# A change to a kernel

A Trainium2 kernel in raw Bass. Each change is traced through the code before it is run; then its result is given, and at the end why.

## The inputs

From the reference program:

~~~python
D_MODEL = 1024
BATCH = 1
SEQ = 128
DEPTH = 2
DEC_BATCH = 1
DEC_SEQ = 512
PAST_LEN = 128
GRID_W = 64
Q_BLOCK = 128
ROPE_BASE = 10000.0
NORM_EPS = 1e-6
HA = 4
DA = 64
HB = 4
NOPE = 64
ROPE_B = 32
VB = 128
Q_LORA = 192
KV_LORA = 128
HC = 8
NC = 64
W_LORA = 64
A_LORA = 64
G_LORA = 128
WKV_LN_EPS = 64e-5
WKV_DECAY_SCALE = 0.606531
HD = 8
PD = 64
G_SSM = 2
NS = 64
CHUNK = 128
D_INNER = HD * PD
CONV_CH = D_INNER + 2 * G_SSM * NS
F_FF = 2816
A_COLS = 3 * HA * 2 * DA
B_COLS = Q_LORA + KV_LORA + ROPE_B
C_COLS = 3 * HC * NC + 2 * W_LORA + 2 * A_LORA + G_LORA
D_COLS = D_INNER + CONV_CH + HD
MIX_WIDTH = HA * 2 * DA + HB * VB
kernel_name = 'hybrid_diffusion_trunk_step'
~~~

The reference program's inputs, by name, type and shape:

~~~text
x_prompt: float32 [1, 128, 1024]
x_sample: float32 [1, 512, 1024]
cache_l0_k: float32 [1, 4, 128, 128]
cache_l0_v: float32 [1, 4, 128, 128]
cache_l0_ckv: float32 [1, 128, 128]
cache_l0_kpe: float32 [1, 128, 32]
state_l1_wkv_fwd: float32 [1, 8, 64, 64]
state_l1_wkv_bwd: float32 [1, 8, 64, 64]
state_l1_ssm_fwd: float32 [1, 8, 64, 64]
state_l1_ssm_bwd: float32 [1, 8, 64, 64]
c: float32 [1, 1024]
c_ctx: float32 [1024]
ada_w_0: float32 [1024, 6144]
ada_b_0: float32 [6144]
norm1_0: float32 [1024]
norm2_0: float32 [1024]
ffn_up_0: float32 [1024, 5632]
ffn_conv_w_0: float32 [3, 5632]
ffn_conv_b_0: float32 [5632]
ffn_down_0: float32 [2816, 1024]
l0_w_in: float32 [1024, 1888]
l0_lambda_q1: float32 [64]
l0_lambda_k1: float32 [64]
l0_lambda_q2: float32 [64]
l0_lambda_k2: float32 [64]
l0_subln: float32 [128]
l0_q_norm: float32 [192]
l0_w_uq: float32 [192, 384]
l0_kv_norm: float32 [128]
l0_w_ukv: float32 [128, 768]
l0_w_out: float32 [1024, 1024]
ada_w_1: float32 [1024, 6144]
ada_b_1: float32 [6144]
norm1_1: float32 [1024]
norm2_1: float32 [1024]
ffn_up_1: float32 [1024, 5632]
ffn_conv_w_1: float32 [3, 5632]
ffn_conv_b_1: float32 [5632]
ffn_down_1: float32 [2816, 1024]
l1_w_in: float32 [1024, 3208]
l1_mu: float32 [1920]
l1_w0: float32 [2, 512]
l1_w2: float32 [2, 64, 512]
l1_a0: float32 [2, 512]
l1_a2: float32 [2, 64, 512]
l1_g2: float32 [128, 512]
l1_k_k: float32 [512]
l1_k_a: float32 [512]
l1_r_k: float32 [8, 64]
l1_ln_w: float32 [512]
l1_ln_b: float32 [512]
l1_conv_w: float32 [3, 768]
l1_conv_b: float32 [768]
l1_A_log: float32 [2, 8]
l1_dt_bias: float32 [2, 8]
l1_D: float32 [2, 8]
l1_gnorm: float32 [512]
l1_w_out: float32 [1024, 1024]
norm_f: float32 [1024]
~~~

## The kernel

This version passes the check below. Parts that the changes do not touch are left out, as marked.

~~~python
import math
from contextlib import ExitStack
import numpy as np
import concourse.bass as bass
from concourse import mybir
F32 = mybir.dt.float32
F32R = mybir.dt.float32r
ALU = mybir.AluOpType
ACT = mybir.ActivationFunctionType
AXX = mybir.AxisListType.X
P = 128
D = 1024
KT = D // P
NL, NP_, NPAST = 512, 128, 128
NT = NL + NP_
NK = NT + NPAST
FF = 2816
FT = FF // P
# ... lines 19 to 21 left out
QK = NOPE + ROPE
HC, NC_ = 8, 64
HD, PD, NS = 8, 64, 64
NCH = NT // P
DEC = 0.606531
EPS = 1e-6
ADA_FIRST = 4
RING = 2
BATCH = (24 - ADA_FIRST) // 2
COND0 = 2 * (BATCH - 1)
SLOT = 4096
SEG = ((0, NL), (NL, NT))
HALF = ((0, NT // 2), (NT // 2, NT))
DT_ROWS = ((0, 0), (8, 0), (16, 0), (32, 1), (40, 1), (48, 1), (64, 0), (96, 1))
def param_columns():
    at, n = {}, 0
# ... lines 38 to 44 left out
        at[name] = n
        n += w
    return at, n
def const_columns():
    at, n = {}, 0
# ... lines 50 to 52 left out
        at[name] = (n, w)
        n += w
    return at, n
def build(nc, t_in, t_out):
# ... lines 57 to 59 left out
    with ctx:
# ... lines 61 to 65 left out
        def bank(b, n=512, p0=0, p1=P):
            return ps_all[p0:p1, 512 * b:512 * b + n]
# ... lines 68 to 84 left out
        small = sb("small", 160)
        cond_b = sb("cond", COND0 + 32 * KT)
        WN = 30528
        work = placed("work", WN)
# ... lines 89 to 104 left out
        def pc(name, i=0, w=1, p0=0, p1=P):
            return par[p0:p1, PC[name] + i:PC[name] + i + w]
# ... lines 107 to 111 left out
        def plan():
            def ada(l, b):
                blocks.append(("ada", kblock(t_in[f"ada_w_{l}"], 512 * b, 512 * b + 512)))
            for l in range(2):
# ... lines 116 to 129 left out
                for b in range(FT // 2):
                    src = up.rearrange("(k p) c -> p k c", p=P)
# ... lines 132 to 138 left out
        for n, (_, parts) in enumerate(blocks):
# ... lines 140 to 143 left out
        def next_block(pe):
            n = used[0]
            used[0] += 1
            _, parts = blocks[n]
# ... lines 148 to 150 left out
        S = {}
        def sg(name):
            if name not in S:
                S[name] = sem(name)
            return S[name]
# ... lines 156 to 162 left out
        class Chain:
            def __init__(self, eng, name):
                self.eng, self.sem, self.n = eng, sg(name), 0
            def __call__(self, ins):
                self.n += 1
                ins.then_inc(self.sem, 1)
                self.eng.wait_ge(self.sem, self.n)
        def mm(pe, out, lhsT, rhs, first=True, last=True):
            return pe.matmul(out, lhsT, rhs, start=first, stop=last)
        def project(pe, pair, lhs, rhs, nk, p1=P, toks=SEG, p0=0, before=None):
# ... lines 173 to 186 left out
        def project_split(pe, pair, wh, wl, xh, xl, nk, before=None, p1=P, toks=HALF, cut=NT // 2):
# ... lines 188 to 266 left out
        def spread(dve, i, half, heads):
# ... lines 268 to 281 left out
        def norm_act(act, shift):
# ... lines 283 to 287 left out
            for t in range(KT):
                act.wait_ge(sg("norm_scaled"), t + 1)
                act.activation(hn(t, 0, NL), hn(t, 0, NL), ACT.Identity, bias=shift(t, 0)).then_inc(sg("hn_ready"), 1)
                act.activation(hn(t, NL, NT), hn(t, NL, NT), ACT.Identity, bias=shift(t, 1)).then_inc(sg("hn_ready"), 1)
# ... lines 292 to 299 left out
        def norm_dve(dve, gain, ch, meanwhile):
            dve.wait_ge(sg("norm_root"), 1)
            ch(dve.reciprocal(root(0, 1), root(0, 1)))
            spread(dve, 0, 2, 1).then_inc(sg("norm_rep"), 1)
# ... lines 304 to 363 left out
        def part_root(act, s, p):
            a, b = PARTS[p]
            act.wait_ge(sg("norm_sum"), part_sem(s, p))
            act.activation(small[:, 110 + a // P:110 + b // P], bank(6 + p, (b - a) // P), ACT.Sqrt, bias=small[:, 16:17],
                           scale=1.0 / D).then_inc(sg("norm_root"), 1)
# ... lines 369 to 373 left out
        def part_spread(dve, s, p, ch):
# ... lines 375 to 378 left out
            dve.tensor_copy(stat[:, NT + a:NT + b].rearrange("p (c x) -> p c x", x=P),
                            r.unsqueeze(2).to_broadcast([P, (b - a) // P, P])).then_inc(sg("norm_rep"), 1)
# ... lines 381 to 420 left out
        def out_w_lo(dve, b, part):
# ... lines 422 to 425 left out
            at = SLOT * (n % RING) + w * part
# ... lines 427 to 532 left out
        tk = area(W0)
# ... lines 534 to 536 left out
        def conv3_dve(dve, acc, psrc, w0, w2, ch, final=None):
# ... lines 538 to 573 left out
        def w_lo_dve(dve, l, f, part, parts):
# ... lines 575 to 578 left out
            at = SLOT * (n % RING) + w * part
# ... lines 580 to 592 left out
        def ffn_pe(pe, l):
            s = 2 * l
            for b in range(FT // 2):
                wh, wl = split_block(pe, l, b)
                def column(n, toks=HALF, before=None):
                    c = 256 * (n % 2) + P * (n // 2 % 2)
                    return project_split(pe, n % 3, lambda k: wh[:, k, c:c + P], lambda k: wl[:, k, c:c + P], xh, xl, KT,
                                         before, toks=toks, cut=up_cut(n))
# ... lines 601 to 604 left out
                if b == 0:
# ... lines 606 to 609 left out
                    column(0, LATE, lambda k: x_ready(pe, s, 1, k)).then_inc(sg("up_prod"), 1)
                    column(1, LATE).then_inc(sg("up_prod"), 1)
                    column(2, LATE).then_inc(sg("up_prod"), 1)
                for n in range(4 * b, 4 * b + 4):
                    if n >= 3:
                        pe.wait_ge(sg("conv_done"), 2 * FT * l + n - 2)
                        column(n).then_inc(sg("up_prod"), 1)
# ... lines 617 to 646 left out
        def ffn_act(act, l, shift):
            for m in range(FT):
                for half in range(2):
# ... lines 650 to 653 left out
                    act.activation(tile(cacc, 2 * (m % 2) + half), spair(n % 3, cut=up_cut(n)), ACT.Identity,
                                   bias=pc(f"ffn_b{l}", half * FT + m), scale=cw(l, 1, half * FT + m))\
# ... lines 656 to 731 left out
        tk = area(W0)
# ... lines 733 to 742 left out
        def rope(dve, x, x_raw, psum, cos, sin, ch, p0=0, p1=P, done=None):
# ... lines 744 to 758 left out
        def m0_w_hi(act, j, part):
# ... lines 760 to 766 left out
            at = SLOT * (i % RING) + w * part
            act.activation(m0_hi[j][:, w * part:w * part + w], ring[:, at:at + w], ACT.Copy).then_inc(sg("in_hi"), 1)
        def m0_w_lo(dve, j, part):
            w = m0_w(j) // 4
            dve.wait_ge(sg("in_hi"), 4 * (j - 1) + part + 1)
            at = SLOT * (m0_block[j] % RING) + w * part
# ... lines 773 to 796 left out
        def mix0_pe(pe):
# ... lines 798 to 825 left out
            for tt in range(5):
# ... lines 827 to 842 left out
                elif tt == 2:
# ... lines 844 to 846 left out
                    mm(pe, bank(5, 2), ones[0:64, :], small[0:64, 26:28]).then_inc(sg("lam_sum"), 1)
# ... lines 848 to 859 left out
        def mix0_act(act):
# ... lines 861 to 864 left out
            for m in range(8):
                act.wait_ge(sg("m0_prod"), n + 1)
                psum = lambda a, b: pair_ap(n % 3, a, b) if m < 4 else spair(n % 3, a, b)
                if m < 4:
                    act.activation(q(m), psum(0, NT), ACT.Copy, scale=DA ** -0.5).then_inc(sg("m0_copied"), 1)
# ... lines 870 to 895 left out
            def squares(k):
# ... lines 897 to 903 left out
            def low_root(k):
                _, mat, scale, eps, _ = low_norms[2][k]
                act.wait_ge(sg("st_sum"), 2 + k)
                act.activation(root(k, 1), bank(6, NCH), ACT.Sqrt, bias=small[:, eps:eps + 1], scale=scale).then_inc(sg("st_root"), 1)
            squares(0)
            for tt in range(5):
# ... lines 910 to 918 left out
                elif tt == 3:
                    act.wait_ge(sg("lam_sum"), 1)
                    act.activation(small[:, 28:30], bank(5, 2), ACT.Exp).then_inc(sg("lam_exp"), 1)
        def mix0_dve(dve, ch):
            lp = par[0:64, PC["lam"]:PC["lam"] + 4].rearrange("p (a b) -> p a b", b=2)
            dve.tensor_tensor(small[0:64, 26:28], lp[:, :, 0], lp[:, :, 1], ALU.mult).then_inc(sg("lam_prod"), 1)
# ... lines 925 to 932 left out
            def roped(m):
                dve.wait_ge(sg("m0_rot"), m + 1)
                if m < 8:
                    src = q(m, 0, NL) if m < 4 else kk_(m - 4, 0, NL)
# ... lines 937 to 941 left out
            def low_spread(k):
                dve.wait_ge(sg("st_root"), k + 1)
                ch(dve.reciprocal(root(k, 1), root(k, 1)))
                spread(dve, k, k % 2, 1).then_inc(sg("st_rep"), 1)
# ... lines 946 to 980 left out
        def att_pe(pe, g):
# ... lines 982 to 1037 left out
            def products(u):
                if 0 <= u < len(units):
                    if g == 1 and u == 0:
                        pe.wait_ge(sg("head_root"), 1)
# ... lines 1042 to 1062 left out
        def att_act(act, g):
# ... lines 1064 to 1066 left out
            def exps(u, s):
# ... lines 1068 to 1076 left out
                act.activation(pb, pair_ap(i % 2, 0, w), ACT.Exp, bias=small[:, c:c + 1],
                               accum_out=small[:, c + 4:c + 5]).then_inc(sg(x + "exp"), 1)
# ... lines 1079 to 1132 left out
        def att_dve(dve, g, ch):
# ... lines 1134 to 1143 left out
            def weigh(u, s):
# ... lines 1145 to 1152 left out
                if s == 0:
                    ins = dve.tensor_scalar(pb, pb, small[:, c + 4:c + 5], None, ALU.mult)
                    ins.then_inc(sg(x + ("half" if g == 0 else "probs")), 1)
                else:
                    pb2 = pr_b[:, (u % 2) * 2 * NT + NT:(u % 2) * 2 * NT + NT + w]
                    ch(dve.tensor_tensor(small[:, c + 4:c + 5], small[:, c + 4:c + 5], small[:, NEGLAM:NEGLAM + 1], ALU.mult))
                    dve.wait_ge(sg(x + "half"), u + 1)
# ... lines 1160 to 1220 left out
        def up0_query_act(act, hd):
            act.wait_ge(sg("u0_prod"), hd + 1)
            act.activation(q_b[0:QK, NT * hd:NT * hd + NT], pair_ap(hd % 2, 0, NT, 0, QK), ACT.Copy,
                           scale=QK ** -0.5).then_inc(sg("u0_copied"), 1)
# ... lines 1225 to 1264 left out
        def up0_act(act):
# ... lines 1266 to 1270 left out
            act.activation(sub_rows, pair_ap(3), ACT.Sqrt, bias=small[:, 16:17], scale=1.0 / P).then_inc(sg("head_root"), 1)
# ... lines 1272 to 1284 left out
        def up0_dve(dve, ch):
# ... lines 1286 to 1293 left out
            dve.wait_ge(sg("head_root"), 1)
            dve.reciprocal(sub_rows, sub_rows).then_inc(sg("sub_spread"), 1)
        CB = WN - 15 * NT - 3 * 512
        tk = area(CB)
        rkv_b, low_b = tk(12 * NT), tk(3 * NT)
        w2s, a2s, g2s = tk(512), tk(512), tk(512)
        r_ = lambda j, a=0, b=NT: tile(rkv_b, j, a, b)
        k_ = lambda j, a=0, b=NT: tile(rkv_b, 4 + j, a, b)
        v_ = lambda j, a=0, b=NT: tile(rkv_b, 8 + j, a, b)
        low = lambda i, a=0, b=NT: tile(low_b, i, a, b)
# ... lines 1304 to 1310 stand in the diff
        in_block = [n for n, b in enumerate(blocks) if b[0] == "win"][-len(IN_COLS):]
        in_start = {sum(IN_COLS[:q]): q for q in range(len(IN_COLS))}
        in_w = lambda q: KT * (IN_CUTS[q][1] - IN_CUTS[q][0])
        def in_rounded(q):
            if q == 0:
                at = SLOT * (in_block[0] % RING) + SLOT // 2
                return wl_b[:, at:at + in_w(0)]
# ... lines 1318 to 1324 left out
        def in_lo(dve, q):
            i, w = in_block[q], in_w(q)
            dve.wait_ge(sg("in_hi"), 12 + q + 1)
            at = SLOT * (i % RING)
# ... lines 1329 to 1334 left out
        def mix1_pe(pe):
            n = 0
            for q, cols in enumerate(IN_COLS):
# ... lines 1338 to 1342 left out
                def column(m, p1=P, toks=HALF, before=None):
                    c = P * m
                    return project_split(pe, n % 3, lambda k: wh[:, k, c:c + p1], lambda k: wl[:, k, c:c + p1], xh, xl, KT,
                                         before, p1, toks, in_cut(n))
# ... lines 1347 to 1350 left out
                if q == 0:
                    column(0, toks=EARLY, before=first)
                    part_turn(pe, 1, 1)
                    n = 1
                    column(1, toks=EARLY)
                    n = 0
                for m in range(cols):
                    if n >= 3:
                        pe.wait_ge(sg("p1_done"), n - 2)
# ... lines 1360 to 1366 stand in the diff
                        pe.wait_ge(sg("dt_raw"), 1)
                        for a, b in HALF:
                            ins = mm(pe, spair(10 % 3, a, b, 0, 104), dt_sel, dt_raw[:, a:b])
                        ins.then_inc(sg("dt_rows"), 1)
                    for j in KK_AT.get(n - 2, ()):
                        pe.wait_ge(sg("head_sq"), 4 + j + 1)
                        for k in range(NCH):
                            ins = pe.matmul(bank(6)[:, 10 * j + 2 * k:10 * j + 2 * k + 2], tile(sqb, j % 2)[:, P * k:P * k + P], blk2,
# ... lines 1375 to 1380 stand in the diff
            if n < 8:
                return xs_b, n - 4, n - 4
# ... lines 1383 to 1386 left out
            return low_b, n - 23, n - 11
        def p1_taps(n):
            _, _, i = p1_dst(n)
            if n < 10:
                return pc("conv_w", i), pc("conv_w", 6 + i), pc("conv_w", 12 + i), pc("conv_b", i)
            return (small[:, MUH + i:MUH + i + 1], small[:, MU1 + i:MU1 + i + 1], small[:, MUH + i:MUH + i + 1], 0.0)
        CONV_N = [n for n in range(4, 26) if n != 10]
        def softplus_act(act):
            act.wait_ge(sg("sp_abs"), 1)
            act.activation(spa[0:104, :], spa[0:104, :], ACT.Exp, scale=-1.0).then_inc(sg("dt_steps"), 1)
            act.wait_ge(sg("dt_steps"), 2)
            act.activation(spa[0:104, :], spa[0:104, :], ACT.Ln, bias=1.0).then_inc(sg("dt_steps"), 1)
        SILU_N = (4, 5, 6, 7, 8, 9, 0, 1, 2, 3)
        def mix1_act(act):
            act.activation(small[0:56, EXPA:EXPA + 1], pc("A_log", 0, 1, 0, 56), ACT.Exp).then_inc(sg("dt_steps"), 1)
            act.wait_ge(sg("mu_ready"), 1)
            for n in range(26):
# ... lines 1404 to 1410 left out
                buf, t, _ = p1_dst(n)
                _, w1, _, b = p1_taps(n)
                act.activation(tile(buf, t), spair(n % 3), ACT.Identity, bias=b, scale=w1).then_inc(sg("p1_centre"), 1)
# ... lines 1414 to 1418 left out
                if 13 <= n < 13 + len(SILU_N):
                    act.wait_ge(sg("p1_done"), 10)
                    buf, t, _ = p1_dst(SILU_N[n - 13])
                    act.activation(tile(buf, t), tile(buf, t), ACT.Silu).then_inc(sg("p1_silu"), 1)
                for j in KK_AT.get(n, ()):
                    act.wait_ge(sg("dq_ready"), 1)
                    act.wait_ge(sg("p1_done"), 16 + j)
# ... lines 1426 to 1431 stand in the diff
                        .then_inc(sg("head_root"), 1)
        spa, dA, cumA = sqb[:, 0:NT], sqb[:, NT:2 * NT], stat[:, 0:NT]
        def softplus_start_dve(dve):
            dve.scalar_tensor_tensor(spa[0:104, :], dq_b[0:104, :], -1.0, dq_b[0:104, :], ALU.mult, ALU.max).then_inc(sg("sp_abs"), 1)
        def decay_dve(dve, ch):
# ... lines 1437 to 1442 left out
            ch(dve.tensor_scalar(dA[0:56, :], dq_b[0:56, :], small[0:56, EXPA:EXPA + 1], -1.0, ALU.mult, ALU.mult))
# ... lines 1444 to 1447 left out
            ch(dve.tensor_tensor(c3(dq_b, 32, 56), c3(dq_b, 32, 56), c3(cumA, 32, 56)[:, :, P - 1:P].to_broadcast([24, 5, P]),
# ... lines 1449 to 1454 left out
            for p0, p1, c0, sign in ((0, 8, 0, -1.0), (32, 40, 32, -1.0), (64, 72, 0, 1.0), (96, 104, 32, 1.0)):
                ins = dve.tensor_scalar(dt_turn[p0:p1, c0:c0 + 8], ident[p0:p1, p0:p1], sign, None, ALU.mult)
# ... lines 1457 to 1469 stand in the diff
                    in_lo(dve, in_start[n] + 1)
                if n < 4:
                    dve.wait_ge(sg("p1_prod"), n + 1)
                    dve.tensor_copy(tile(zg_b, n), spair(n % 3, cut=in_cut(n))).then_inc(sg("p1_done"), 1)
                elif n == 10:
# ... lines 1475 to 1477 left out
                    ins = dve.tensor_scalar(dq_b[0:104, :], spair(n % 3, 0, NT, 0, 104), pc("dt_bias", 0, 1, 0, 104), None, ALU.add)
                    ins.then_inc(sg("p1_done"), 1)
                    dve.wait_ge(sg("p1_done"), n + 1)
                    softplus_start_dve(dve)
                else:
                    c += 1
                    dve.wait_ge(sg("p1_centre"), c)
                    buf, t, _ = p1_dst(n)
                    w0, _, w2, _ = p1_taps(n)
                    conv3_dve(dve, lambda a, b: tile(buf, t, a, b), lambda a, b: spair(n % 3, a, b), w0, w2, ch,
                              sg("p1_done"))
                    if n == 14:
                        decay_dve(dve, ch)
                    if n == 16:
                        ssd_tables_dve(dve, ch)
# ... lines 1493 to 1498 stand in the diff
        tk = area(SSD0 + 2 * 512)
        btok, tokD, de_b = tk(5 * P), tk(5 * 40), tk(16)
# ... lines 1501 to 1503 left out
        tk = area(SSD0 + 2 * IN_W)
        c_reset, c_sel, c_rmask, _, c_gm = tk(NT), tk(6 * P), tk(8), tk(512), tk(2 * P)
        sst = tk(2 * 256)
        SSD_C = SSD0 + 2 * IN_W
        assert SSD_C + NT + 6 * P + 8 + 512 + 2 * P + 512 <= CB
        tk = area(0)
        M_b, _, er_b, ct_b = tk(2 * 1024), tk(2 * 512), tk(2 * 512), tk(2 * 512)
# ... lines 1511 to 1519 left out
        def ssd_expand(dve, i):
            c = EXP_ORDER[i]
            dve.tensor_tensor(exp_r[c][:, :].rearrange("p (r t) -> p r t", t=P),
                              dq_b[:, P * c:P * c + P].unsqueeze(1).to_broadcast([P, 4, P]),
                              c_rmask[:, 0:4].unsqueeze(2).to_broadcast([P, 4, P]), ALU.mult).then_inc(sg("ssd_rows"), 1)
# ... lines 1525 to 1542 left out
        def ssd_prep_act(act):
            for c, (tokens, mixed, _) in enumerate(PREP_BANKS):
# ... lines 1545 to 1549 left out
                if c == 0:
                    act.activation(de_b[:, 0:1], ones[:, 0:1], ACT.Exp)
        def ssd_prep_pe(pe):
# ... lines 1553 to 1563 stand in the diff
                        pe.wait_ge(sg("p1_done"), 26)
                for t in range(4):
                    pe.transpose(bank(tokens)[:, P * t:P * t + P], tile(xs_b, t, P * c, P * c + P), ident[:, :])
# ... lines 1567 to 1630 left out
        def ssd_act(act):
            for u in range(10):
# ... lines 1633 to 1640 left out
                act.activation(er(u), bank(4), ACT.Exp).then_inc(sg("ssd_er"), 1)
# ... lines 1642 to 1645 left out
                for hd in range(8):
                    ins = act.activation(M3[:, hd, :], ps_all[:, 1024 * x + P * hd:1024 * x + P * hd + P], ACT.Exp,
                                         bias=tokD[:, 40 * c + 32 * d + hd:40 * c + 32 * d + hd + 1])
# ... lines 1649 to 1656 stand in the diff
            pool.wait_ge(sg("ssd_tokcp"), 5)
            for u in range(10):
# ... lines 1659 to 1662 left out
                pool.tensor_tensor(by_r(ct_b[:, 512 * x:512 * x + 512]), by_r(er(u)), bc_b[:, NT + P * c:NT + P * c + P].unsqueeze(1).to_broadcast([P, 4, P]),
# ... lines 1664 to 1668 left out
                pool.tensor_tensor(by_head(xde_b, 512 * x), by_head(xtok, 512 * c),
                                   de_b[:, 8 * x:8 * x + 8].unsqueeze(2).to_broadcast([P, 8, 64]), ALU.mult).then_inc(sg("ssd_xde"), 1)
                pool.wait_ge(sg("ssd_xde"), u + 1)
# ... lines 1672 to 1678 stand in the diff
                dve.wait_ge(sg("ssd_de"), u + 1)
                M = M_b[:, 1024 * (u % 2):1024 * (u % 2) + 1024].rearrange("p (g r t) -> p g r t", g=2, r=4)
                dve.tensor_tensor(M, M, gram_b[:, c, :, :].unsqueeze(2).to_broadcast([P, 2, 4, P]), ALU.mult).then_inc(sg("ssd_m"), 1)
# ... lines 1682 to 1705 left out
            for u in range(11):
                if u < 10:
# ... lines 1708 to 1713 stand in the diff
        tk = area(0)
        AR_b, BK_b = tk(2 * (64 + 2 * NT)), tk(3 * NT)
        UV_b, sf_b = tk(4 * NT), tk(512)
# ... lines 1717 to 1723 stand in the diff
        assert 2688 + 3 * NT + 8 * NT + 9 * NT + 3 * 650 + 572 + 2 * P + 13 * 64 <= CB
        assert 2688 + 3 * NT + 8 * NT + 8 * NT + 3 * 650 + 572 + 2 * P + 13 * 64 <= SSD_C + NT + 6 * P + 8 + 512 + 2 * P
# ... lines 1726 to 1728 left out
        en_b, agx_b, km_b = stat[:, 0:650], sqb[:, 0:NT], sqb[:, NT:2 * NT]
        c10 = lambda ap: ap.rearrange("p (c t) -> p c t", c=NC)
# ... lines 1731 to 1735 left out
        one = lambda buf, n: c10(buf[:, NT * (n % 2):NT * (n % 2) + NT])
        X_, XT_ = lambda n: one(X_b, n), lambda n: one(XT_b, n)
        V_, W_, RP_, PH_, ZP_ = c10(V_b), c10(W_b), c10(RP_b), c10(PH_b), c10(ZP_b)
        en65, ep65, sw65 = c10(en_b), c10(cum_b), c10(swx_b)
# ... lines 1740 to 1747 left out
        BESIDE = (
            (("lora", 1, 0), ("uw", -1, 0), ("uw", -1, 1)), (("lora", 1, 1),), (), (("uw", -1, 2), ("scan", 1, 0)),
            (("phi", -1, 0), ("phi", -1, 1), ("z", -1, 0)), (("phi", -1, 2), ("prod", 1, 0), ("z", -1, 1)),
            (("chain", -1, 0), ("prod", 1, 1), ("yi", -1, 0), ("prod", 1, 2), ("yi", -1, 1), ("chain", -1, 1)), (("vt", 1, 0),),
            (("prod", 1, 3), ("prod", 1, 4)), (("chain", -1, 2), ("vt", 1, 1)), (("atok", 1, 0),),
            (("vt", 1, 2), ("gram", 1, 0), ("chain", -1, 3)), (("gram", 1, 1),), (("chain", -1, 4),),
            (("gram", 1, 2), ("chain", -1, 5)), (("atok", 1, 1), ("lkv", 1, 0), ("chain", -1, 6)),
            (("bktok", 1, 0), ("lkv", 1, 1)), (("chain", -1, 7), ("bktok", 1, 1)), (("x0", 1, 0), ("chain", -1, 8)),
            (("x0", 1, 1), ("ye", -1, 0), ("ye", -1, 1)))
        TURNED = (0, "scan", 1, 2, 3)
        ONCE = {1: (("sums", 0, 0),), 4: (("spread", 1, 0),), 6: (("turn", 1, 0),), 7: (("turn", 1, 1), ("spread", 2, 0)),
# ... lines 1759 to 1767 stand in the diff
                [("yi", n, 0), ("yi", n, 1)] + [("chain", n, i) for i in range(9)] + [("ye", n, 0), ("ye", n, 1)]
        def wkv_order():
            yield from wkv_first()
            for n in range(JOBS):
                for slot, beside in enumerate(BESIDE):
# ... lines 1773 to 1776 left out
                    for kind, to, i in beside:
                        if 0 <= n + to < JOBS:
                            if kind != "vt" or (n + to) % 2 == 0:
# ... lines 1780 to 1794 left out
        def claim(pe, kind, n, i, x=0):
            u = piece_use[kind, n, i][x]
            if u >= 3:
                pe.wait_ge(read_sem(4 + u % 3), u // 3)
# ... lines 1799 to 1805 stand in the diff
            for kind, n, i in wkv_order():
                j, d = n // 2, n % 2
                if kind == "sums":
                    to = claim(pe, kind, n, i)
                    pe.wait_ge(sg("head_sq"), 4 + 4 + 1)
                    for t in range(4):
                        for c in range(NCH):
# ... lines 1813 to 1815 left out
                elif kind == "turn":
                    pe.wait_ge(sg("wkv_spread"), n + 1)
# ... lines 1818 to 1822 left out
                elif kind == "lora":
# ... lines 1824 to 1826 left out
                    ins.then_inc(sg("wkv_lora"), 1)
# ... lines 1828 to 1846 left out
                elif kind == "vt":
                    to = claim(pe, kind, n, i)
                    for w in range(4 * i, min(4 * i + 4, 11)):
                        at = (8 + j) * NT + 64 * (w - 1)
                        ins = pe.transpose(bank(to)[:, P * (w - 4 * i):P * (w - 4 * i) + P], work[:, CB + at:CB + at + P], ident[:, :])
                    ins.then_inc(sg("wkv_vt"), 1)
                elif kind == "atok":
# ... lines 1854 to 1857 left out
                    for c in range(c0, c1):
                        for e in range(2):
                            p0, p1 = ROWS[e]
                            at = 1344 * (n % 2) + 64 + P * c - 64 * e
# ... lines 1862 to 1864 left out
                elif kind == "lkv":
                    if i == 0:
                        pe.wait_ge(*evacuated("gram", n, 2, 1))
                        if d == 0:
                            pe.wait_ge(*evacuated("vt", n, 2))
# ... lines 1870 to 1917 left out
                elif kind == "uw":
# ... lines 1919 to 1921 left out
                    for half in range(2):
                        pe.wait_ge(*evacuated("atok", n, half, 1))
# ... lines 1924 to 1929 left out
                elif kind == "phi":
                    pe.wait_ge(*evacuated("uw", n, i))
                    for half in range(2):
                        pe.wait_ge(*evacuated("bktok", n, half, 1))
# ... lines 1934 to 1949 left out
                elif kind == "chain":
                    c, _ = chain_steps(d)[0][i]
# ... lines 1952 to 1978 left out
        def wkv_act(act):
            act.wait_ge(sg("wkv_half"), 1)
            for kind, n, i in wkv_order():
                j, d = n // 2, n % 2
                half = lambda x=0: bank(bank_of(kind, n, i, x), 320).rearrange("p (c t) -> p c t", c=5)
# ... lines 1984 to 1991 left out
                elif kind == "lora":
                    act.wait_ge(sg("wkv_lora"), 2 * n + i + 1)
                    done(act.activation(sw65[:, 5 * i:5 * i + 5, 1:65], half(), ACT.Tanh,
                                        bias=hb_b[:, 4 * d + j:4 * d + j + 1], scale=0.5))
                    done(act.activation(c10(agx_b)[:, 5 * i:5 * i + 5, :], half(1), ACT.Tanh,
                                        bias=hb_b[:, 8 + 4 * d + j:9 + 4 * d + j], scale=0.5), 1)
                elif kind == "scan":
                    act.wait_ge(sg("wkv_scan"), n + 1)
                    act.activation(en_b[:, :], cum_b[:, :], ACT.Exp, scale=-0.5 * DEC)
                    act.activation(cum_b[:, :], cum_b[:, :], ACT.Exp, scale=0.5 * DEC).then_inc(sg("wkv_exp"), 1)
# ... lines 2002 to 2009 left out
                elif kind == "vt":
                    act.wait_ge(sg("wkv_vt"), 3 * j + i + 1)
                    w0, w1 = 4 * i, min(4 * i + 4, 11)
# ... lines 2013 to 2022 left out
                elif kind == "lkv":
                    act.wait_ge(sg("wkv_lkv"), 2 * n + i + 1)
                    c0, c1 = HALF5[i]
                    done(act.activation(RH(n)[:, c0:c1, 0, :], half(), ACT.Copy))
                elif kind == "x0":
                    act.wait_ge(sg("wkv_x0"), 2 * n + i + 1)
                    c0, c1 = HALF5[i]
                    done(act.activation(X_(n)[:, c0:c1, :], half(), ACT.Copy))
                elif kind == "uw":
# ... lines 2032 to 2035 left out
                    for e in range(2):
                        p0, p1 = ROWS[e]
# ... lines 2038 to 2054 stand in the diff
                j, d = n // 2, n % 2
                kk3, r3, ag3, km3 = c10(merged(j)), c10(r_(j)), c10(agx_b), c10(km_b)
                psum = lambda w, k, x=0: bank(bank_of(kind, n, i, x), w * k).rearrange("p (c t) -> p c t", t=w)
                done = lambda ins, x=0: ins.then_inc(read_sem(bank_of(kind, n, i, x)), 1)
                if kind == "spread":
                    if TURNED[n] == "scan":
                        dve.wait_ge(*evacuated("sums", 0, 0))
                        ch(dve.reciprocal(root(0, 1), root(0, 1)))
                        dve.tensor_copy(spread_of(n).rearrange("p (c x) -> p c x", c=NCH),
                                        root(0, 1).unsqueeze(2).to_broadcast([P, NCH, P])).then_inc(sg("wkv_spread"), 1)
                    else:
                        at = KK_ROOT + 10 * TURNED[n]
                        r = small[:, at:at + 10].rearrange("p (c e) -> p c e", c=NCH)
                        dve.tensor_copy(spread_of(n).rearrange("p (c e x) -> p c e x", c=NCH, e=2),
                                        r.unsqueeze(3).to_broadcast([P, NCH, 2, 64])).then_inc(sg("wkv_spread"), 1)
                elif kind == "turn":
# ... lines 2071 to 2077 left out
                    else:
                        t = TURNED[n]
                        ins = dve.scalar_tensor_tensor(merged(t, P * c0, P * c1), k_(t, P * c0, P * c1), pc("k_k", t), factor,
                                                       ALU.mult, ALU.mult)
                    done(ins)
                elif kind == "scan":
                    dve.wait_ge(sg("wkv_sw"), 2 * n + 2)
                    dve.tensor_tensor_scan(cum_b[:, :], c_reset2[:, :], swx_b[:, :], 0.0, ALU.mult, ALU.add)\
                        .then_inc(sg("wkv_scan"), 1)
                elif kind == "prod":
                    up, dn = (slice(1, 65), slice(0, 64))
                    fall_r, fall_a, rise = (en65[:, :, up], en65[:, :, dn], ep65[:, :, up]) if d == 0 else \
                        (ep65[:, :, dn], ep65[:, :, up], en65[:, :, dn])
# ... lines 2091 to 2096 stand in the diff
                        dve.wait_ge(sg("wkv_ag"), n + 1)
                        dve.wait_ge(sg("wkv_exp"), n + 1)
# ... lines 2099 to 2173 left out
                            ins = dve.tensor_tensor(to, to, bank(bank_of(kind, n, i))[:, 64 * (a - c0):64 * (b - c0)], ALU.add)
                    done(ins)
# ... lines 2176 to 2182 stand in the diff
                    pool.wait_ge(*evacuated("lora", n, i))
                    sw = sw65[:, 5 * i:5 * i + 5, 1:65]
                    pool.tensor_scalar(sw, sw, 1.0, None, ALU.add).then_inc(sg("wkv_sw"), 1)
                    pool.wait_ge(sg("wkv_sw"), 2 * n + i + 1)
                    if i == 1:
# ... lines 2188 to 2194 stand in the diff
                    pool.wait_ge(*evacuated("gram", n, 2, 1))
                    for e in range(2):
                        p0, p1 = ROWS[e]
                        pl(pool.tensor_tensor(XT_(n)[p0:p1], G_(n)[p0:p1, :, e, 0:64],
                                              wlev(d, 0)[p0:p1].unsqueeze(1).to_broadcast([64, NC, 64]), ALU.mult))
                    pool.tensor_tensor(XT_(n), XT_(n), c_id64[:, :].unsqueeze(1).to_broadcast([P, NC, 64]), ALU.add)\
                        .then_inc(sg("wkv_xt0"), 1)
                    pool.wait_ge(sg("wkv_xt0"), n + 1)
                elif kind == "vcopy":
                    pool.wait_ge(*evacuated("vt", n - 1, 2))
# ... lines 2205 to 2213 left out
        tk = area(0)
# ... lines 2215 to 2218 left out
        def post_pe(pe):
# ... lines 2220 to 2244 left out
            def turn(j):
# ... lines 2246 to 2286 left out
        def post_dve(dve, ch):
# ... lines 2288 to 2294 left out
            for j in range(4):
                dve.wait_ge(sg("st_root"), st0[j] + 1)
                ch(dve.reciprocal(root(st0[j], 2), root(st0[j], 2)))
                spread(dve, st0[j], st0[j] % 2, 2).then_inc(sg("st_rep"), 1)
                dve.wait_ge(sg("st_turned"), st0[j] + 1)
                dve.scalar_tensor_tensor(merged(j), merged(j), pc("ln_w", j), pair_ap(3), ALU.mult, ALU.mult).then_inc(sg("st_used"), 1)
# ... lines 2301 to 2310 left out
        def _(pe):
# ... lines 2312 to 2342 left out
        def _(act):
# ... lines 2344 to 2372 left out
        def _(dve):
# ... lines 2374 to 2421 left out
        def _(pool):
            con = t_in["const"]
            cs = lambda name, p0=0, p1=P: con[p0:p1, CC[name][0]:CC[name][0] + CC[name][1]]
            def store(dst, src):
                pool.dma_start(dst, src).then_inc(sg("stored"), 16)
# ... lines 2427 to 2432 left out
            for dst, src in ((blk[:, :], cs("blk")), (cosA, cs("cosA")), (sinA, cs("sinA")), (cosB, cs("cosB")), (sinB, cs("sinB")), (rotA, cs("rotA")), (rotB, cs("rotB")),
# ... lines 2434 to 2437 left out
                pool.dma_start(dst, src).then_inc(sg("m0_loaded"), 16)
# ... lines 2439 to 2450 left out
            for dst, src in ((c_reset, cs("reset")), (c_sel, cs("sel6")), (c_rmask, cs("rmask")), (c_gm, cs("gmask")),
                             (sst, t_in["ssm0"])):
                pool.dma_start(dst, src).then_inc(sg("ssd_loaded"), 16)
            for dst, src in ((w2s, t_in["l1_w2"].rearrange("i r n -> (i r) n")), (a2s, t_in["l1_a2"].rearrange("i r n -> (i r) n")),
# ... lines 2455 to 2460 stand in the diff
            store(t_out["ssm"], sst)
            assert SCAN_STORED == 16 * outs[0]
# ... lines 2463 to 2475 left out
        def _(sp):
            for n, (_, parts) in enumerate(blocks):
# ... lines 2478 to 2481 left out
                for src, kt, c0, width, row in parts:
                    dst = ring[:, (n % RING) * SLOT:(n % RING) * SLOT + kt * row].rearrange("p (k c) -> p k c", k=kt)
                    sp.dma_start(dst[:, :, c0:c0 + width], src).then_inc(full[n % RING], 16)
def pack_columns(v):
    return np.ascontiguousarray(np.asarray(v).reshape(-1, P).T)
def shape_constants():
    at, n = const_columns()
# ... lines 2489 to 2544 left out
def lay_out(inp):
    f = {k: np.asarray(v) for k, v in inp.items()}
    at, n = param_columns()
# ... lines 2548 to 2572 left out
    small = np.zeros((P, 2), np.float32)
# ... lines 2574 to 2615 left out
~~~

## The check

Each version is built for the chip and then run in the instruction-level simulator with its race detector on. The run must end, and the outputs must be finite and agree with the reference within bounds. A version can fail by a data race, a semaphore race, a deadlock, NaN or inf, wrong values, a read of memory that it has not written, or a refusal by the build. The simulator fills memory that was never written with NaN and refuses most reads of bytes that still belong to an earlier tile.

## Change 1, to the kernel above

~~~diff
--- before.py
+++ after.py
@@ -1304,7 +1304,8 @@
         tk = area(W0)
         zg_b, xs_b, bc_b, dq_b = tk(4 * NT), tk(4 * NT), tk(2 * NT), tk(NT)
         SSD0 = W0 + 11 * NT
-        KK_ROOT, MUH, MU1, DSUM, KA1, EXPA = 24, 64, 79, 94, 98, 102
+        KK_ROOT, MUH, MU1, DSUM, EXPA = 24, 64, 79, 94, 106
+        hb_b, ka_b = small[:, 142:158], small[:, 98:106]
         IN_W = KT * 264
         wi_b = rounded("w_in_hi", "work", SSD0, 2 * IN_W)
         IN_COLS = (2, 2, 2, 2, 3, 2, 2, 2, 2, 2, 2, 2, 1)
@@ -1360,7 +1361,8 @@
                     if n < 2:
                         ins = column(m, toks=LATE, before=(lambda k: x_ready(pe, 1, 1, k)) if n == 0 else None)
                     else:
-                        ins = column(m, 8 if n == 10 else P)
+                        ins = column(m, 8 if n == 10 else P,
+                                     before=(lambda k: first_lora(pe, 0) if k == 5 else None) if n == 25 else None)
                     ins.then_inc(sg("p1_prod"), 1)
                     n += 1
                     if n == 12:
@@ -1375,6 +1377,33 @@
                                             start=j == 0 and k == 0, stop=True, skip_group_check=True)
                         ins.then_inc(sg("head_sum"), 1)
                 released.append((sg("p1_prod"), n))
+        def first_lora(pe, i):
+            if i == 0:
+                pe.wait_ge(sg("lora_loaded"), 48)
+                pe.wait_ge(sg("head_root"), 2)
+                pe.wait_ge(sg("low_ready"), 1)
+                pe.wait_ge(sg("p1_done"), 25)
+            else:
+                pe.wait_ge(sg("low_ready"), 3)
+            for to, w, src, (p0, p1) in ((6, w2s, 0, (0, 64)), (7, a2s, NT, (64, P))):
+                ins = mm(pe, bank(to, 320), w[p0:p1, 0:P], low_b[p0:p1, src + 320 * i:src + 320 * i + 320])
+            ins.then_inc(sg("wkv_lora"), 1)
+        def first_bend(act, i):
+            act.wait_ge(sg("wkv_lora"), i + 1)
+            half = lambda b: bank(b, 320).rearrange("p (c t) -> p c t", c=5)
+            act.activation(sw65[:, 5 * i:5 * i + 5, 1:65], half(6), ACT.Tanh, bias=hb_b[:, 0:1], scale=0.5)\
+                .then_inc(sg("low_ready"), 1)
+            act.activation(c10(agx_b)[:, 5 * i:5 * i + 5, :], half(7), ACT.Tanh, bias=hb_b[:, 8:9], scale=0.5)\
+                .then_inc(sg("low_ready"), 1)
+        def first_sum_pool(pool, pl):
+            for i in range(2):
+                pool.wait_ge(sg("low_ready"), 2 + 2 * i)
+                sw = sw65[:, 5 * i:5 * i + 5, 1:65]
+                pool.tensor_scalar(sw, sw, 1.0, None, ALU.add).then_inc(sg("wkv_sw"), 1)
+            pool.wait_ge(sg("low_ready"), 5)
+            pl(pool.tensor_scalar(km_b[:, :], agx_b[:, :], ka_b[:, 0:1], ka_b[:, 4:5], ALU.mult, ALU.add))
+            pool.tensor_tensor(km_b[:, :], km_b[:, :], k_(0), ALU.mult).then_inc(sg("wkv_km"), 1)
+            pool.wait_ge(sg("wkv_km"), 1)
         def p1_dst(n):
             if n < 4:
                 return zg_b, n, None
@@ -1426,6 +1455,13 @@
                     if j >= 2:
                         act.wait_ge(sg("head_sum"), 1 + j - 1)
                     act.activation(tile(sqb, j % 2), k_(j), ACT.Square, scale=pc("k_k", j)).then_inc(sg("head_sq"), 1)
+                if n == 24:
+                    act.wait_ge(sg("wkv_half"), 1)
+                    act.wait_ge(sg("p1_done"), 24)
+                    act.activation(low(0), low(0), ACT.Tanh).then_inc(sg("low_ready"), 1)
+                    first_bend(act, 0)
+                if n == 25:
+                    first_bend(act, 1)
                 if n == 23:
                     act.wait_ge(sg("head_sum"), 1 + 4)
                     act.activation(small[:, KK_ROOT:KK_ROOT + 40], bank(6, 40), ACT.Sqrt, bias=small[:, 17:18])\
@@ -1457,13 +1493,16 @@
             ins.then_inc(sg("dq_ready"), 1)
         def mix1_dve(dve, ch):
             ch(dve.tensor_scalar(small[:, MUH:MUH + 15], pc("mu", 0, 15), 0.5, None, ALU.mult))
-            ch(dve.tensor_scalar(small[:, KA1:KA1 + 4], pc("k_a", 0, 4), -1.0, 1.0, ALU.mult, ALU.add))
             ch(dve.tensor_tensor(small[:, DSUM:DSUM + 4], pc("Dskip", 0, 4), pc("Dskip", 4, 4), ALU.add))
             dve.tensor_scalar(small[:, MU1:MU1 + 15], pc("mu", 0, 15), -1.0, 1.0, ALU.mult, ALU.add).then_inc(sg("mu_ready"), 1)
             ch(dve.memset(dq_b[:, :], 0.0))
             ch(dve.memset(dt_sel, 0.0))
             for row, _ in DT_ROWS:
                 ch(dve.tensor_copy(dt_sel[:, row:row + 8], ident[0:8, 0:8]))
+            for at, name in ((0, "w0"), (8, "a0")):
+                ch(dve.tensor_scalar(hb_b[:, at:at + 8], pc(name, 0, 8), 0.5, None, ALU.mult))
+            ch(dve.tensor_scalar(ka_b[:, 0:4], pc("k_a", 0, 4), 0.5, None, ALU.mult))
+            dve.tensor_scalar(ka_b[:, 4:8], pc("k_a", 0, 4), -0.5, 1.0, ALU.mult, ALU.add).then_inc(sg("wkv_half"), 1)
             c = 0
             for n in range(26):
                 if n in in_start and in_start[n] + 1 < len(IN_COLS):
@@ -1493,6 +1532,7 @@
                     if 17 <= n < 22:
                         ssd_expand(dve, n - 17)
                     if n == 24:
+                        ch(dve.memset(sw65[:, :, 0], 0.0))
                         dve.wait_ge(sg("head_root"), 2)
                         dve.reciprocal(small[:, KK_ROOT:KK_ROOT + 40], small[:, KK_ROOT:KK_ROOT + 40])
             dve.wait_ge(sg("p1_done"), 26)
@@ -1553,11 +1593,12 @@
             pe.wait_ge(sg("dq_ready"), 1)
             pe.wait_ge(sg("dt_steps"), 4)
             pe.wait_ge(sg("p1_silu"), 10)
+            first_lora(pe, 1)
             for c, (tokens, mixed, second) in enumerate(PREP_BANKS):
                 if c == 0:
                     pe.wait_ge(sg("p1_done"), 25)
                 elif c == 1:
-                    pe.wait_ge(sg("head_root"), 2)
+                    pe.wait_ge(sg("low_ready"), 5)
                 else:
                     pe.wait_ge(sg("ssd_tokcp"), c - 1)
                     if c == 2:
@@ -1649,8 +1690,11 @@
                 ins.then_inc(sg("ssd_exp"), 1)
                 act.wait_ge(sg("ssd_exp"), u + 1)
                 act.activation(de_b[:, 8 * x:8 * x + 8], M3[:, :, end], ACT.Copy).then_inc(sg("ssd_de"), 1)
+                if u == 7:
+                    act.wait_ge(sg("wkv_scan"), 1)
+                    act.activation(en_b[:, :], cum_b[:, :], ACT.Exp, scale=-0.5 * DEC)
+                    act.activation(cum_b[:, :], cum_b[:, :], ACT.Exp, scale=0.5 * DEC).then_inc(sg("wkv_exp"), 1)
             act.wait_ge(sg("p1_done"), 26)
-            act.activation(low(0), low(0), ACT.Tanh)
             act.activation(low(2), low(2), ACT.Tanh, scale=0.5).then_inc(sg("low_ready"), 1)
         def ssd_pool(pool, loads):
             by_head = lambda b, o: b[:, o:o + 512].rearrange("p (h t) -> p h t", t=64)
@@ -1672,7 +1716,7 @@
                 if 1 <= u <= len(loads):
                     pool.wait_ge(sg("ssd_tok"), 5)
                     pool.wait_ge(sg("ssd_skip"), 4)
-                    pool.dma_start(*loads[u - 1]).then_inc(sg("wkv_loaded"), 16)
+                    pool.dma_start(*loads[u - 1]).then_inc(sg("reset_loaded" if u == 1 else "wkv_loaded"), 16)
         def ssd_dve(dve, ch):
             def weigh(u):
                 d, c = UNITS[u]
@@ -1708,6 +1752,16 @@
                     weigh(u)
                 if u >= 1:
                     back(u - 1)
+                if u == 5:
+                    dve.wait_ge(sg("reset_loaded"), 16)
+                    dve.wait_ge(sg("wkv_sw"), 2)
+                    dve.tensor_tensor_scan(cum_b[:, :], c_reset2[:, :], swx_b[:, :], 0.0, ALU.mult, ALU.add)\
+                        .then_inc(sg("wkv_scan"), 1)
+                if u == 7:
+                    dve.wait_ge(sg("wkv_scan"), 1)
+                    r = small[:, KK_ROOT:KK_ROOT + 10].rearrange("p (c e) -> p c e", c=NCH)
+                    dve.tensor_copy(spread_of(0).rearrange("p (c e x) -> p c e x", c=NCH, e=2),
+                                    r.unsqueeze(3).to_broadcast([P, NCH, 2, 64])).then_inc(sg("wkv_spread"), 1)
             dve.wait_ge(sg("ssd_state"), 10)
         NC, CL, JOBS = NT // 64, 64, 8
         GSZ = NC * 2 * 192
@@ -1717,7 +1771,7 @@
         assert 2688 + 3 * NT + 4 * NT + 512 >= W0 + 4 * NT
         c_reset2, c_wmask, c_wlev, c_id64 = tk(650), tk(2 * P), tk(12 * 64), tk(64)
         assert 2688 + 3 * NT + 4 * NT + 512 + 650 + 2 * P + 13 * 64 <= W0 + 8 * NT
-        pv_b, hb_b = tk(36), tk(24)
+        pv_b, _ = tk(36), tk(24)
         RH_b, X_b, XT_b = tk(4 * NT), tk(2 * NT), tk(2 * NT)
         cum_b, swx_b = tk(650), tk(650)
         V_b, W_b, RP_b, PH_b, ZP_b = tk(NT), tk(NT), tk(NT), tk(NT), tk(NT)
@@ -1759,9 +1813,9 @@
                 9: (("turn", 2, 0), ("turn", 2, 1), ("spread", 3, 0)), 11: (("turn", 3, 0), ("turn", 3, 1), ("spread", 4, 0)),
                 13: (("turn", 4, 0), ("turn", 4, 1))}
         def wkv_first():
-            return [("lora", 0, 0), ("lora", 0, 1), ("spread", 0, 0), ("turn", 0, 0), ("turn", 0, 1), ("scan", 0, 0), ("squares", 0, 0)] + \
+            return [("turn", 0, 0), ("turn", 0, 1)] + [("vt", 0, i) for i in range(3)] + [("squares", 0, 0)] + \
                 [("prod", 0, i) for i in range(5)] + \
-                [("gram", 0, i) for i in range(3)] + [("bktok", 0, 0), ("bktok", 0, 1)] + [("vt", 0, i) for i in range(3)] + \
+                [("gram", 0, i) for i in range(3)] + [("bktok", 0, 0), ("bktok", 0, 1)] + \
                 [("atok", 0, 0), ("atok", 0, 1), ("lkv", 0, 0), ("lkv", 0, 1), ("x0", 0, 0), ("x0", 0, 1)]
         def wkv_last(n):
             return [("uw", n, q) for q in range(3)] + [("phi", n, q) for q in range(3)] + [("z", n, 0), ("z", n, 1)] + \
@@ -1799,7 +1853,7 @@
             return 4 + u % 3
         VX = lambda g: bank(2 * g, 320).rearrange("p (c t) -> p c t", c=5)
         TT = lambda g: bank(2 * g + 1, 320).rearrange("p (c t) -> p c t", c=5)
-        spread_of = lambda q: (X_b, XT_b)[q % 2][:, NT:2 * NT]
+        spread_of = lambda q: (X_b, XT_b)[q % 2][:, NT:2 * NT] if q else swx_b[:, 0:NT]
         square_of = lambda t: (RH_b, UV_b)[t // 2][:, 2 * NT + NT * (t % 2):3 * NT + NT * (t % 2)]
         TURN3 = ((0, 3), (3, 5))
         def wkv_pe(pe):
@@ -2038,17 +2092,12 @@
                         ins = act.activation(UV(n)[p0:p1, c0:c1, e, :], uw[p0:p1, :, 0:64], ACT.Copy)
                     done(ins)
         def wkv_dve(dve, ch):
-            for at, name in ((0, "w0"), (8, "a0")):
-                ch(dve.tensor_scalar(hb_b[:, at:at + 8], pc(name, 0, 8), 0.5, None, ALU.mult))
-            ch(dve.tensor_scalar(hb_b[:, 16:20], pc("k_a", 0, 4), 0.5, None, ALU.mult))
-            dve.tensor_scalar(hb_b[:, 20:24], pc("k_a", 0, 4), -0.5, 1.0, ALU.mult, ALU.add).then_inc(sg("wkv_half"), 1)
-            dve.wait_ge(sg("low_ready"), 1)
+            dve.wait_ge(sg("low_ready"), 6)
             ch(dve.tensor_scalar(low(2), low(2), 0.5, 0.5, ALU.mult, ALU.add))
             ch(dve.memset(pv_b[:, :], 1.0))
-            ch(dve.memset(sw65[:, :, 0], 0.0))
             for at in (0, 1344):
                 ch(dve.memset(AR_b[:, at:at + 64], 0.0))
-            dve.wait_ge(sg("wkv_loaded"), 16 * 5)
+            dve.wait_ge(sg("wkv_loaded"), 16 * 4)
             many = lambda ap, k: ap.unsqueeze(1).to_broadcast([P, k, ap.shape[1]])
             links = 0
             for kind, n, i in wkv_order():
@@ -2091,6 +2140,8 @@
                     if i == 0:
                         if d == 0:
                             dve.wait_ge(*evacuated("turn", TURNED.index(j), 1))
+                        if n == 0:
+                            ch(dve.memset(sw65[:, :, 0], 0.0))
                         dve.wait_ge(sg("wkv_km"), n + 1)
                         dve.scalar_tensor_tensor(agx_b[:, :], agx_b[:, :], 1.0, merged(j), ALU.add, ALU.mult).then_inc(sg("wkv_ag"), 1)
                     elif i == 1:
@@ -2176,7 +2227,8 @@
             dve.wait_ge(sg("wkv_s"), 10 * JOBS)
         def wkv_pool(pool):
             pl = Chain(pool, "pool_chain")
-            pool.wait_ge(sg("wkv_loaded"), 16 * 5)
+            pl.n = 1
+            pool.wait_ge(sg("wkv_loaded"), 16 * 4)
             for kind, n, i in wkv_order():
                 j, d = n // 2, n % 2
                 if kind == "lora":
@@ -2188,7 +2240,7 @@
                         pool.wait_ge(*evacuated("lora", n, 1, 1))
                         if n >= 1:
                             pool.wait_ge(sg("wkv_prod"), n)
-                        pl(pool.tensor_scalar(km_b[:, :], agx_b[:, :], hb_b[:, 16 + j:17 + j], hb_b[:, 20 + j:21 + j], ALU.mult, ALU.add))
+                        pl(pool.tensor_scalar(km_b[:, :], agx_b[:, :], ka_b[:, j:j + 1], ka_b[:, 4 + j:5 + j], ALU.mult, ALU.add))
                         pool.tensor_tensor(km_b[:, :], km_b[:, :], k_(j), ALU.mult).then_inc(sg("wkv_km"), 1)
                         pool.wait_ge(sg("wkv_km"), n + 1)
                 elif kind == "gram" and i == 2:
@@ -2455,6 +2507,7 @@
                              (g2s, t_in["l1_g2"])):
                 pool.dma_start(dst, src).then_inc(sg("lora_loaded"), 16)
             pool.wait_ge(sg("lora_loaded"), 48)
+            first_sum_pool(pool, Chain(pool, "pool_chain"))
             ssd_pool(pool, ((c_reset2, cs("reset65")), (c_wmask, cs("wmask")), (c_wlev, cs("wlev")), (c_id64, cs("id64")),
                             (s0_b, t_in["wkv0"])))
             leave_phase(pool, POOL_)
~~~

### Trace

1. Inventory, in diff order.
 - Constants: `KA1` goes; `EXPA` moves 102 -> 106; `hb_b` = `small[:, 142:158]`, `ka_b` = `small[:, 98:106]`.
 - `mix1_pe`: column 25 gets a `before` that calls `first_lora(pe, 0)` at k == 5.
 - New `first_lora` (banks 6, 7), `first_bend` (writes `sw65`, `agx_b`), `first_sum_pool` (`swx_b`, `km_b`).
 - `mix1_act`: Tanh of `low(0)` and half 0 at n == 24, half 1 at n == 25.
 - `mix1_dve`: fills `hb_b`, `ka_b`, increments `wkv_half`; `sw65` column 0 memset at n == 24.
 - `ssd_prep_pe`: `first_lora(pe, 1)`; c == 1 waits `low_ready` 5.
 - `ssd_act`: exponentials at u == 7; `low_ready` becomes 6 at the end. `ssd_pool`: first load counts on `reset_loaded`.
 - `ssd_dve`: scan at u == 5, spread at u == 7. `spread_of(0)` moves to `swx_b`.
 - WKV: job 0's lora, scan and spread leave the order; `vt` moves ahead; waits 5 -> 4 loads; `pl.n = 1`; pool scalars from `ka_b`; column-0 memset repeated in `prod` 0.

2. Columns of `small`, 160 wide. KK 24..63, MUH 64..78, MU1 79..93, DSUM 94..97, `ka_b` 98..105, EXPA 106, norm roots from 110 (`small[:, 110 + a // P...]`), `hb_b` 142..157. The printed ranges do not overlap. Old `hb_b[16+j]` and `[20+j]` become `ka_b[j]` and `ka_b[4+j]`, with the same factors 0.5 and (-0.5, 1.0). All `root` columns are not printed, nor is every possible reader of `KA1`; no printed line still names it.

3. Can PE reach `first_lora(pe, 0)` and pass its waits? They are `lora_loaded` 48, `head_root` 2, `low_ready` 1, `p1_done` 25.
 - `lora_loaded`: these DMAs follow the `ssd_loaded` ones on the pool queue, and those bring `c_reset` and others for the phase. The waits before them are left out, but no printed line ties them to column 25.
 - `head_root` 2: ACT at n == 23 waits `head_sum` 5. Squares are issued at keys of `KK_AT`, which cannot exceed 23, since ACT would otherwise stop at n == 23 before issuing them. PE uses `KK_AT.get(n - 2)` after its increment, so key 23 is served at n = 25, before column 25. Closed.
 - `low_ready` 1: ACT at n == 24 waits `wkv_half` 1 (DVE, before its loop) and `p1_done` 24 (column 23).
 - `p1_done` 25: DVE at n = 24 needs ACT's `p1_centre` for 24, which ACT issues before `first_bend`.
 ACT then waits `wkv_lora` 1, which PE gives within column 25. No cycle.

4. How often does `project_split` call `before(k)`? Its body is left out. One call per k gives `wkv_lora` = 1; a second call would disturb the count. The printed lines do not show repetition, so this remains a small unknown.

5. Second half. PE waits `dq_ready` 1, `dt_steps` 4, `p1_silu` 10, then `low_ready` 3. `p1_silu` reaches 10 at ACT n = 22. ACT's n == 25 block stands after its centre activation, so DVE can finish column 25 meanwhile. `low_ready` runs 1 (Tanh), 2, 3 (half 0), 4, 5 (half 1), 6 (`low(2)`), all incremented by ACT. `wkv_lora` 2 releases half 1. No cycle shows; the producer of the fourth `dt_steps` is not printed, but ACT must deliver what it owes before `ssd_prep_act`, and its loop has nothing after n = 25.

6. Banks 6 and 7. `head_root` 2 proves that ACT read the KK sums out of bank 6. The second `first_lora` overwrites them only after `low_ready` 3, both reads of half 0. Prep c == 1 formerly waited `head_root` 2 and now `low_ready` 5, after both reads of half 1. The two matmuls use rows 0..63 and 64..127, different row tiles, but different banks; the Trainium skill's PSUM page forbids different row tiles in one bank only. One increment on the last matmul is enough, since the TensorE page gives matmul completion in program order. An output of 320 fp32 fits a bank.

7. Rows of the second matmul: `a2s` uses 64..127 with bias `hb_b[:, 8:9]`, direction 0. Is that the wrong direction? The DMA keeps the order of `l1_a2`, but `lay_out` and the old lora lines 1824 to 1826 are left out, so the packed order there may be swapped. A split over two row halves fits concurrent row tiles. No printed line settles it.

8. Addresses of `swx_b` and `cum_b`. Adding `AR_b` 2688, `BK_b` 1920, `UV_b` 2560, `sf_b` 512, tables 1738, 60, `RH_b` 2560, X 1280, XT 1280 puts `cum_b` at 14598..15247 and `swx_b` at 15248..15897. The asserts hold W0 between 5010 and 5120; the SSD buffers in `area(0)` sum to 5120, which fits W0 = 5120 and SSD0 = 12160. Then `wi_b` spans 12160..16383 with halves of 2112, so both buffers lie in its upper half. Does column 25 still read weights there? Block q = 12 has one column, 8 * 128 = 1024 words, and `btok` starts at `SSD0 + 2 * 512`, just beyond 1024 words of the lower half; that fits q = 12 in the lower half. Block 11's reads are over once `p1_done` is 25: DVE's memset follows its own conv of 24, and ACT's bend follows `wkv_lora`. Lines 1501 to 1503 could place another SSD buffer there, but the move of `spread_of(0)` away from X_b, whose second half 12678..13317 meets `btok`, shows overlap with SSD data being avoided.

9. `agx_b` and `km_b` lie in `sqb`, last used by the KK squares, whose PE reads end before `head_root` 2. `en_b` lies in `stat`; `cumA` uses it earlier. SSD use of `stat` at u >= 7 is not printed.

10. Pool. `first_sum_pool` waits `low_ready` 2, adds to half 0, waits 4, adds to half 1 (`wkv_sw` 2), waits 5, then `km_b`. `hb_b` and `ka_b` are ordered through `wkv_half` to ACT to `low_ready`. `pool_chain` reaches 1; `wkv_pool` starts at `pl.n = 1`, so its first wait is 2. Job 1 waits `wkv_sw` 3 and 4: consistent. `wkv_km` 1 serves `prod` 0.

11. Scan. DVE at u == 5 waits `reset_loaded` 16, issued at pool u = 1. That load waits `ssd_skip` 4; if DVE supplied it only after u = 5, pool would already be stuck before the `xde` of u = 2, which earlier `back` trips need. Column 0 was zeroed at n == 24, so all 650 columns are defined. ACT at u == 7 waits `wkv_scan` 1. Job 1's scan needs `wkv_sw` 4 and gives `wkv_scan` 2. Closed.

12. Spread into `swx_b[:, 0:NT]` at u == 7 destroys column 0. DVE waits `wkv_scan` 1 first, so the scan's read is over. The reciprocal of KK roots at n == 24 precedes the waited conv of n = 25 on the same engine; VectorE is strict FIFO. PE's `turn` 0 reads it; `prod` 0 memsets column 0 again after `evacuated("turn", ..., 1)`. Lora 1 writes columns 1..64 only after `wkv_lora` 3, issued by PE behind its turn reads. Job 1's scan follows the memset on DVE. Closed.

13. WKV order and counts. Four loads on `wkv_loaded` give 64, matching both printed waits; `c_reset2` was waited at u == 5. `vt` 0 runs before `squares` and `prod`; only `work` past CB is read. Its destination lines are left out; `lkv` still follows it. In `wkv_pe` the loop starts directly at its `def`, and the engines use `leave_phase`, so bank reuse after SSD rests on that, not on the removed lora pieces.

14. Forecast. Every printed count and lifetime closes. The riskiest new access is the reuse of `swx_b` for the job 0 spread, closed by `dve.wait_ge(sg("wkv_scan"), 1)` and the repeated memset in `prod`. What remains rests on left-out lines: the calls of `before`, the rows of `a2s`, SSD buffers near 14598. A pass is expected.

Verdict before the run: it passes the check (chance of passing: 73 in 100).

### Result

The version passed the check. It also gave the right result on a Trainium2 chip.

## Why change 1 passed

A near version failed with a data race:

~~~text
RaceCondition: Single-core race (core 0)
READ(work) without proper synchronization with prior op WRITE(work) that updates lora_loaded to 16, but this READ only waited on lora_loaded >= 0. The prior op is SDMA packets on SWDGE queue 0 (qPoolDynamic) engines 0,1,2,3,4,5,6,7,8,9,10,11,12,13,14,15 (#28 on engine 0).
Prior Instruction I-21649 :  PL DMACopy out=[dt.float32@work_set+28992:[[30528, 128], [1, 512]]] in=[dt.float32@in_l1_w2_set:[[512, 128], [1, 512]]] queue=qPoolDynamic mode=Copy oob_is_err=True cce_op=AluOpType.bypass single_packet=False ant_dge_precooked=False  update:S[lora_loaded]+=16
[cut]
~~~

From that version to this one (the hunks that bear on the fault; 6 others are left out):

~~~diff
--- before.py
+++ after.py
@@ -1380,4 +1380,5 @@
         def first_lora(pe, i):
             if i == 0:
+                pe.wait_ge(sg("lora_loaded"), 48)
                 pe.wait_ge(sg("head_root"), 2)
                 pe.wait_ge(sg("low_ready"), 1)
~~~

The easiest break is the early read of the low-rank weights. `first_lora(pe, 0)` now runs inside column 25 and uses `w2s` and `a2s` as stationary operands. The pool queue loads them, with `g2s`, by three DMAs that each add 16 to `lora_loaded`.

Pool's own `pool.wait_ge(sg("lora_loaded"), 48)` holds only Pool. PE's other waits there, `head_root`, `low_ready` and `p1_done`, are raised by ACT and DVE in the printed lines, none of which waits for these loads first. The added `pe.wait_ge(sg("lora_loaded"), 48)` is what orders PE behind all three; the later `first_lora(pe, 1)` follows it on the same queue.

The near version lacks that line. Its message names the `l1_w2` copy into `work` at 28992 and a read that waited on `lora_loaded >= 0`. By the printed sizes, `w2s` starts at 19392 + 7680 + 1920 = 28992. The reader is cut off; likely it is the first matmul on `w2s`.

The deciding rule comes from the message, and the Trainium skill's DMA page agrees: data has landed only once the full increment has arrived. In the kernel before the change the matmuls stood in `wkv_pe`, after Pool's wait and `leave_phase`; PE's side of that boundary is left out. The near version on a chip: not run.

The trace in hindsight. The forecast was right. Step 3 decided the key access only in part: it quotes `lora_loaded` 48 but tests it as a deadlock question, never asking who writes `w2s` before PE reads it. Step 14 accordingly ranks the `swx_b` reuse as riskiest. The sums of step 8, 14598 and 15248, recount correctly.

Steps 4, 7, 8, 9 and 13 rested on left-out lines. The simulator pass and the right chip result settle steps 4 and 7: the call count fits and the direction rows of `a2s` are right. The simulator found no conflict in the SSD buffers or `stat`; those lines remain unprinted.

To carry over. When a matmul is moved earlier into another phase, list each operand's loading DMA and check that the engine now reading it waits, itself or through a chain of waits, for the full count; a wait on the issuing queue alone does not order that engine.
